# A change to a kernel

A Trainium2 kernel in raw Bass. Each change is traced through the code before it is run; then its result is given, and at the end why.

## The inputs

From the reference program:

~~~python
D_MODEL = 2048
BATCH = 1
SEQ = 256
DEPTH = 1
CHUNK = 64
HEAD_DIM = 128
EPS = 1e-6
A_HEADS = D_MODEL // HEAD_DIM
A_LEFT_CHUNKS = 8
A_BAND = (A_LEFT_CHUNKS + 1) * CHUNK
A_MAX_REL = 128
A_WIDTH = A_HEADS * HEAD_DIM
B_HEADS = D_MODEL // (2 * HEAD_DIM)
B_QK_WIDTH = B_HEADS * 2 * HEAD_DIM
B_V_WIDTH = B_HEADS * 2 * HEAD_DIM
Q_BLOCK = 128
C_WIDTH = D_MODEL
C_GROUPS = 16
CONV_K = 3
N_BRANCH = 3
D_FF = 4 * D_MODEL
IN_COLS = 3 * A_WIDTH + 2 * B_QK_WIDTH + B_V_WIDTH + 3 * C_WIDTH
kernel_name = "chunk_causal_hybrid_gated_trunk"
_drawn_inputs = setup_inputs
def setup_inputs(seed: int = 0) -> dict:
    key = jax.random.key(seed)
    ks = jax.random.split(key, 24)
    f32 = jnp.float32
    def nrm(k, shape, scale):
        return jax.random.normal(k, shape, f32) * scale
    D = D_MODEL
    return {
        "x": nrm(ks[0], (BATCH, SEQ, D), 1.0),
        "norm1_g": 1.0 + nrm(ks[1], (DEPTH, D), 0.02),
        "w_in": nrm(ks[2], (DEPTH, D, IN_COLS), D ** -0.5),
        "w_gate": nrm(ks[3], (DEPTH, D, N_BRANCH * D), D ** -0.5),
        "b_gate": nrm(ks[4], (DEPTH, N_BRANCH * D), 0.01),
        "a_qn_g": 1.0 + nrm(ks[5], (DEPTH, HEAD_DIM), 0.02),
        "a_kn_g": 1.0 + nrm(ks[6], (DEPTH, HEAD_DIM), 0.02),
        "a_rel_bias": nrm(ks[7], (DEPTH, A_HEADS, 2 * A_MAX_REL + 1), 0.1),
        "b_qn_g": 1.0 + nrm(ks[8], (DEPTH, HEAD_DIM), 0.02),
        "b_kn_g": 1.0 + nrm(ks[9], (DEPTH, HEAD_DIM), 0.02),
        "b_lq1": nrm(ks[10], (DEPTH, HEAD_DIM), 0.1),
        "b_lk1": nrm(ks[11], (DEPTH, HEAD_DIM), 0.1),
        "b_lq2": nrm(ks[12], (DEPTH, HEAD_DIM), 0.1),
        "b_lk2": nrm(ks[13], (DEPTH, HEAD_DIM), 0.1),
        "b_subln_g": 1.0 + nrm(ks[14], (DEPTH, 2 * HEAD_DIM), 0.02),
        "c_conv_w": nrm(ks[15], (DEPTH, CONV_K, C_WIDTH), CONV_K ** -0.5),
        "w_o": nrm(ks[16], (DEPTH, D, D), D ** -0.5),
        "norm2_g": 1.0 + nrm(ks[17], (DEPTH, D), 0.02),
        "w_mlp1": nrm(ks[18], (DEPTH, D, D_FF), D ** -0.5),
        "w_mlp2": nrm(ks[19], (DEPTH, D_FF, D), D_FF ** -0.5),
    }
def setup_inputs(seed=0):
    import zlib
    import numpy as np
    out = dict(_drawn_inputs(seed))
    spreads = {}
    factors = {'b_gate': 8.0,
     'a_qn_g': 8.0,
     'a_kn_g': 8.0,
     'a_rel_bias': 8.0,
     'b_qn_g': 6.439,
     'b_kn_g': 6.013,
     'b_subln_g': 7.569,
     'norm2_g': 3.45}
    for name, (base, spread) in spreads.items():
        noise = np.random.default_rng([zlib.crc32(name.encode()), seed]).standard_normal(out[name].shape)
        drawn = base * np.exp(spread * noise) if base else spread * noise
        out[name] = __import__('jax').numpy.asarray(drawn.astype(out[name].dtype))
    for name, factor in factors.items():
        out[name] = (out[name] * factor).astype(out[name].dtype)
    return out
~~~

## The kernel

This version passes the check below. Parts that the changes do not touch are left out, as marked.

~~~python
import math
from contextlib import ExitStack
import concourse.bass as bass
from concourse import mybir
def build_trunk(nc, x, norm1_g, w_in, w_gate, b_gate, a_qn_g, a_kn_g, a_rel_bias, b_qn_g, b_kn_g,
                b_lq1, b_lk1, b_lq2, b_lk2, b_subln_g, c_conv_w, w_o, norm2_g, w_mlp1, w_mlp2, out):
    F32, F32R = mybir.dt.float32, mybir.dt.float32r
    ALU, ACT, AX = mybir.AluOpType, mybir.ActivationFunctionType, mybir.AxisListType
    MUL, ADD, SUB = ALU.mult, ALU.add, ALU.subtract
    P = 128
    D = x.shape[2]
    NB = x.shape[1] // P
    T = NB * P
    N = 512
    KT = D // P
    STEPS = KT // 2
    HD = 128
    GROUPS = D // N
    NC = 12
    MAPS = N // HD
    KT4 = N // P
# ... lines 22 to 24 left out
    EXT = 384
# ... lines 26 to 29 left out
    RAW, RING = 4, 4
    AHEAD = RING - 1
    QUARTERS = w_mlp1.shape[2] // D
    WO0 = GROUPS * NC
    MLP0 = WO0 + GROUPS
    MC = 2 * GROUPS
    K_A, Q_A, V_A, G_A, K_B, Q_B, V_B, G_B, C_G, X_C, B_G, G_C = range(NC)
    PARTS = {K_A: (w_in, D), Q_A: (w_in, 0), V_A: (w_in, 2 * D), G_A: (w_gate, 0),
             K_B: (w_in, 4 * D), Q_B: (w_in, 3 * D), V_B: (w_in, 5 * D), G_B: (w_gate, D),
             C_G: (w_in, 7 * D), X_C: (w_in, 8 * D), B_G: (w_in, 6 * D), G_C: (w_gate, 2 * D)}
    def by_ktile(w):
        return w[0].rearrange("(k p) n -> p k n", p=P)
    ctx = ExitStack()
    with ctx:
        def sb(name, shape, dt=F32):
            return ctx.enter_context(nc.sbuf_tensor(name, shape, dt))
        def sem(name):
            return ctx.enter_context(nc.semaphore(name))
        act_in = sb("act_in", [P, 2, KT, T], F32R)
        act_mid = sb("act_mid", [P, 2, KT, T], F32R)
        raw = sb("raw", [P, RAW, 4, N])
        w_hi = sb("w_hi", [P, RING, 2, N], F32R)
        w_lo = sb("w_lo", [P, RING, 2, N], F32R)
        resid = sb("resid", [P, NB, D])
        kbuf = sb("kbuf", [P, NB, N])
        qbuf = sb("qbuf", [P, NB, N])
        vbuf = sb("vbuf", [P, NB, N])
# ... lines 57 to 63 stand in the diff
        conv_w = sb("conv_w", [P, 3, N])
        gate_b = sb("gate_b", [P, 3, N])
# ... lines 66 to 72 stand in the diff
        lam_v = vbuf[:, 0, :].rearrange("p (v d) -> p v d", v=4)
        lam2 = sb("lam2", [P, 2])
        lam_e = sb("lam_e", [P, 2])
        neg_lam = sb("neg_lam", [P, 1])
        ss_x = sb("ss_x", [P, NB, 4])
        ss_h = sb("ss_h", [P, NB, 4])
# ... lines 79 to 94 left out
        rel_ext = nc.dram_tensor("rel_ext", (D // HD, EXT), F32, kind="Internal")
        acc = [ctx.enter_context(nc.psum_tensor(f"acc{p}", [P, NB, N], F32)) for p in range(2)]
        side = [ctx.enter_context(nc.psum_tensor(f"side{p}", [P, 2 * N], F32)) for p in range(2)]
        s3 = sbuf_s[:, :].rearrange("p (m k) -> p m k", m=MAPS)
        scratch = sbuf_s[:, 0:NB * N]
        scratch2 = scratch.rearrange("p (b n) -> p b n", b=NB)
# ... lines 101 to 107 stand in the diff
        step_done = sem("step_done")
        acc_read = [sem(f"acc_read{p}") for p in range(2)]
# ... lines 110 to 116 stand in the diff
        rel_stored = sem("rel_stored")
        rel_loaded = sem("rel_loaded")
# ... lines 119 to 131 stand in the diff
        rx_done = sem("rx_done")
        kq_gain_done = sem("kq_gain_done")
# ... lines 134 to 143 left out
        k_hi = sem("k_hi")
        q_hi = sem("q_hi")
# ... lines 146 to 160 left out
        taps_done = sem("taps_done")
        tap_sum = sem("tap_sum")
# ... lines 163 to 169 stand in the diff
        rh_done = sem("rh_done")
        hid_squared = sem("hid_squared")
# ... lines 172 to 174 left out
        SIDE = [["kT_a", "scores_a", "pT_a", "kT_b", "scores_b", "pT_b", "mixT"],
                ["qT_a", "scores_a", "pT_a", "out_a", "qT_b", "scores_b", "out_b"]]
        FIRST_SIDE = GROUPS // 2
        def side_no(p, g, name):
            return g * len(SIDE[p]) + (FIRST_SIDE + SIDE[p].index(name) + 1)
        H2_SIDE = FIRST_SIDE + GROUPS * len(SIDE[0])
# ... lines 181 to 183 left out
        def read_no(chunk):
            return chunk // 2 + 1
# ... lines 186 to 189 left out
        def _(sp):
            def column(g, col=0):
                return g * N + col if isinstance(g, int) else (g + 1) * N + (col - N)
            def load_weights(w, chunk, n0):
                for q in range(RAW):
                    sp.wait_ge(lo_ready, (chunk - 1) * STEPS + 2 * q + 2)
                    sp.dma_start(raw[:, q, :, :], by_ktile(w)[:, 4 * q:4 * q + 4, bass.ds(n0, N)]) \
                        .then_inc(raw_full[q], 16)
            def load_down(w, chunk, f, n):
                wk = w[0].rearrange("(k p) n -> p k n", p=P)
                for q in range(RAW):
                    sp.wait_ge(lo_ready, (chunk - 1) * STEPS + 2 * q + 2)
                    sp.dma_start(raw[:, q, :, :], wk[:, bass.ds(f * KT + 4 * q, 4), n * N:(n + 1) * N]) \
                        .then_inc(raw_full[q], 16)
            def load_group_constants(g):
                first = isinstance(g, int) and g == 0
                if first:
                    sp.wait_ge(rel_stored, 16)
                else:
                    sp.wait_ge(side_read[1], side_no(1, g - 1, "scores_a"))
# ... lines 210 to 212 left out
                if not first:
                    sp.wait_ge(conv_done, g + 1)
                taps = c_conv_w[0, :, bass.ds(column(g), N)]
                sp.dma_start(conv_w[:, :, :], taps.partition_broadcast(P)).then_inc(taps_in, 16)
                if not first:
                    sp.wait_ge(gate_done, g * 3)
                bias = b_gate[0, :].rearrange("(j n) -> j n", j=3)[:, bass.ds(column(g), N)]
                sp.dma_start(gate_b[:, :, :], bias.partition_broadcast(P)).then_inc(gateb_in, 16)
            def group_chunks(g, chunks):
                for c in chunks:
                    if c == 1 and not (isinstance(g, int) and g == 0):
                        load_group_constants(g)
                    w, col = PARTS[c]
                    load_weights(w, chunk_of(g, c), column(g, col))
            xr = x[0].rearrange("(b p) d -> p b d", p=P)
            w, col = PARTS[0]
# ... lines 229 to 237 stand in the diff
                group_chunks(i, range(2, NC))
                group_chunks(i + 1, range(2))
# ... lines 240 to 248 stand in the diff
                for n in range(GROUPS):
                    load_down(w_mlp2, f * MC + (MLP0 + GROUPS + n), f, n)
            with sp.Fori(0, QUARTERS) as f:
                quarter(f)
            outr = out[0].rearrange("(b p) d -> p b d", p=P)
            for n in range(GROUPS):
                last = MLP0 + QUARTERS * MC - GROUPS + n
                sp.wait_ge(acc_read[last % 2], read_no(last))
                sp.dma_start(outr[:, :, n * N:(n + 1) * N], resid[:, :, n * N:(n + 1) * N]) \
                    .then_inc(stored, 16)
            sp.wait_ge(stored, 16 * GROUPS)
        @block.tensor
        def _(pe):
            def product(o, left, right, start=True, stop=True):
                nc.tensor.matmul(o, left[0], right[0], start=start, stop=False)
                nc.tensor.matmul(o, left[0], right[1], start=False, stop=False)
                return nc.tensor.matmul(o, left[1], right[0], start=False, stop=stop)
            def transpose_tile(pair, src):
                for t in range(KT4):
                    for b in range(NB):
                        last = nc.tensor.transpose(side[pair][:, t * T + b * P:t * T + (b + 1) * P],
                                                   src[:, b, t * P:(t + 1) * P], ident[:, :])
                return last
            def step(chunk, parity, s, act):
                pe.wait_ge(lo_ready, chunk * STEPS + (s + 1))
# ... lines 274 to 281 left out
            def free_acc(g, per, c):
                pe.wait_ge(acc_read[c % 2], acc_no(g, per, c) - 1)
            def start_side(pair, no):
                pe.wait_ge(side_read[pair], no - 1)
            def transpose_keys(g, c):
                no = side_no(0, g, "kT_a" if c == K_A else "kT_b")
# ... lines 288 to 293 left out
                last.then_inc(side_full[0], 1)
            def transpose_queries(g, c):
                no = side_no(1, g, "qT_a" if c == Q_A else "qT_b")
                start_side(1, no)
                pe.wait_ge(acc_read[c % 2], acc_no(g, NC, c))
                for m in range(MAPS):
                    for b in range(NB):
                        last = nc.tensor.transpose(side[1][:, m * T + b * P:m * T + (b + 1) * P],
                                                   qbuf[:, b, m * HD:(m + 1) * HD], ident[:, :])
                last.then_inc(side_full[1], 1)
            def scores(g, br):
# ... lines 305 to 316 stand in the diff
                pe.wait_ge(exp_done, g * 2 + 1)
                for t in list(range(8, 12)) + list(range(8)):
                    m, part = t // 3, t % 3
                    o = side[t // 8][:, (t % 8) * P:(t % 8 + 1) * P]
                    last = nc.tensor.transpose(o, s3[:, m, part * P:(part + 1) * P], ident[:, :])
                    if t == 11:
                        last.then_inc(side_full[1], 1)
                last.then_inc(side_full[0], 1)
            def transpose_probs_b(g):
                start_side(0, side_no(0, g, "pT_b"))
                pe.wait_ge(comb_done, g + 1)
                for t in range(6):
                    m, part = 2 * (t // 3), t % 3
                    last = nc.tensor.transpose(side[0][:, t * P:(t + 1) * P],
                                               s3[:, m, part * P:(part + 1) * P], ident[:, :])
                last.then_inc(side_full[0], 1)
            def values(g, br, heads, width):
                start_side(1, side_no(1, g, "out_" + br))
                pe.wait_ge(side_read[0], side_no(0, g, "pT_" + br))
                c = V_A if br == "a" else V_B
                pe.wait_ge(acc_read[c % 2], acc_no(g, NC, c))
                for h in range(heads):
                    cols = slice(h * width, (h + 1) * width)
# ... lines 340 to 345 left out
                last.then_inc(side_full[1], 1)
            def transpose_mix(g):
                start_side(0, side_no(0, g, "mixT"))
                pe.wait_ge(mix_done, g + 1)
                transpose_tile(0, mix).then_inc(side_full[0], 1)
            def group_chunks(g, chunks):
                first = isinstance(g, int) and g == 0
                for c in chunks:
                    for s in range(STEPS):
                        if s == 0 and not (first and c < 2):
                            free_acc(g, NC, c)
                        if (c, s) == (0, 5) and not first:
                            transpose_mix(g - 1)
                        elif (c, s) == (1, 5):
                            transpose_keys(g, K_A)
                        elif (c, s) == (2, 2):
                            transpose_queries(g, Q_A)
                        elif (c, s) == (3, 0):
                            scores(g, "a")
                        elif (c, s) == (4, 1):
                            transpose_probs_a(g)
                        elif (c, s) == (4, 5):
                            values(g, "a", MAPS, HD)
                        elif (c, s) == (5, 5):
                            transpose_keys(g, K_B)
                        elif (c, s) == (6, 2):
                            transpose_queries(g, Q_B)
                        elif (c, s) == (7, 0):
                            scores(g, "b")
                        elif (c, s) == (8, 1):
                            transpose_probs_b(g)
                        elif (c, s) == (8, 4):
                            values(g, "b", MAPS // 2, 2 * HD)
                        if first and c == 0:
                            if s % 2 == 0:
                                pe.wait_ge(side_read[s // 2 % 2], s // 4 + 1)
                            if s == 1:
                                transpose_x(1)
                            elif s == 2:
                                transpose_x(2)
                            elif s == 4:
                                transpose_x(3)
                        step(chunk_of(g, c), c % 2, s, act_in)
# ... lines 389 to 407 stand in the diff
                        free_acc(0, 2, WO0 + n)
                        if n == 0:
                            pe.wait_ge(side_read[0], side_no(0, GROUPS - 2, "mixT"))
                    if (n, s) == (0, 5):
                        transpose_mix(GROUPS - 1)
                    if (n, s) == (0, 6):
                        pe.wait_ge(side_read[0], side_no(0, GROUPS - 1, "mixT"))
# ... lines 415 to 417 left out
            def transpose_hidden(f, j):
                start_side(0, f * GROUPS + (HID_SIDE + j + 1))
                pe.wait_ge(acc_read[j % 2], f * (MC // 2) + read_no(MLP0 + j))
                transpose_tile(0, qbuf).then_inc(side_full[0], 1)
            def quarter_chunks(f, chunks):
                first = isinstance(f, int) and f == 0
                for j in chunks:
                    for s in range(STEPS):
                        if s == 0:
                            pe.wait_ge(acc_read[j % 2], f * (MC // 2) + (MLP0 + j) // 2)
                        if first and j == 0:
                            if s == 0:
                                pe.wait_ge(side_read[0], H2_SIDE + GROUPS - 1)
                            elif s == 3:
                                transpose_h2(GROUPS - 1)
                            elif s == 6:
                                pe.wait_ge(side_read[0], H2_SIDE + GROUPS)
                        if 1 <= j <= GROUPS and s == 2:
                            transpose_hidden(f, j - 1)
                        if j == GROUPS and s == 0:
                            pe.wait_ge(side_read[0], f * GROUPS + (HID_SIDE + GROUPS - 1))
                        if j == GROUPS and s == 6:
                            pe.wait_ge(side_read[0], f * GROUPS + (HID_SIDE + GROUPS))
# ... lines 441 to 445 left out
            quarter_chunks(QUARTERS - 1, range(1, MC))
        @block.scalar
# ... lines 448 to 454 stand in the diff
                                     ACT.Copy).then_inc(hi_ready, 1)
            def result_of(chunk):
                act.wait_ge(step_done, chunk * STEPS + STEPS)
            def evacuate(g, c, dst):
                result_of(chunk_of(g, c))
                nc.scalar.activation(dst[:, 0, :], acc[c % 2][:, 0, :], ACT.Copy, scale=r_x[:, 0:1])
                nc.scalar.activation(dst[:, 1, :], acc[c % 2][:, 1, :], ACT.Copy, scale=r_x[:, 1:2]) \
                    .then_inc(acc_read[c % 2], 1)
# ... lines 463 to 474 stand in the diff
                cols = slice(0, T) if b == 1 else slice(T, T + P)
                for m in range(MAPS):
                    i = b * MAPS + m
                    last = nc.scalar.activation(s3[:, m, cols], s3[:, m, cols], ACT.Exp,
# ... lines 479 to 481 left out
            def gate(g, c):
                act.wait_ge(acc_read[c % 2], acc_no(g, NC, c))
                nc.scalar.activation(gbuf[:, :, :], gbuf[:, :, :], ACT.Sigmoid).then_inc(gate_done, 1)
            def probs_out(g, br, tiles):
                act.wait_ge(side_full[0], side_no(0, g, "pT_" + br))
                nc.scalar.activation(pT[:, 0:tiles, :],
                                     side[0][:, 0:tiles * P].rearrange("p (t k) -> p t k", k=P),
                                     ACT.Copy).then_inc(side_read[0], 1)
            def square_sums_b(g):
                act.wait_ge(side_full[1], side_no(1, g, "out_b"))
                act.wait_ge(rsum_done, g * 2 + 2)
                for b in range(NB):
                    for h in range(2):
                        i = 2 * b + h
                        m = MAPS * b + 2 * h
                        cols = slice(b * N + h * 2 * HD, b * N + (h + 1) * 2 * HD)
                        last = nc.scalar.activation(scratch[:, cols], side[1][:, cols], ACT.Square,
                                                    scale=r_sum[:, m:m + 1],
                                                    accum_out=ss_b[:, i:i + 1])
                last.then_inc(ssb_done, 1)
            def shift_u(g):
                act.wait_ge(acc_read[X_C % 2], acc_no(g, NC, X_C))
                act.wait_ge(zero_rows, g + 1)
# ... lines 505 to 510 stand in the diff
                                     side[pair][:, :].rearrange("p (t k) -> p t k", t=KT4),
                                     ACT.Copy).then_inc(act_hi, 1)
            def group_chunks(g, chunks):
                first = isinstance(g, int) and g == 0
                for c in chunks:
                    for s in range(STEPS):
# ... lines 517 to 530 stand in the diff
                            if s == 1:
                                gate(g - 1, G_C)
                            elif s == 5:
                                split_high(0, side_no(0, g - 1, "mixT"), act_mid, g - 1)
# ... lines 535 to 550 left out
                        elif (c, s) == (4, 2):
                            act.wait_ge(conv_done, g + 1)
# ... lines 553 to 573 left out
                        elif (c, s) == (9, 0):
                            evacuate(g, C_G, kbuf)
# ... lines 576 to 590 stand in the diff
            group_chunks(0, [0])
            act.wait_ge(lam_sum, 1)
# ... lines 593 to 595 left out
            group_chunks(0, [1])
# ... lines 597 to 600 left out
            def x1_squares(n):
                act.wait_ge(acc_read[n % 2], read_no(WO0 + n))
# ... lines 603 to 608 left out
            for n in range(GROUPS):
                for s in range(STEPS):
                    round_weights(WO0 + n, s + AHEAD)
                    if (n, s) == (0, 1):
                        gate(GROUPS - 1, G_C)
                    elif (n, s) == (0, 5):
                        split_high(0, side_no(0, GROUPS - 1, "mixT"), act_mid, GROUPS - 1)
# ... lines 616 to 622 stand in the diff
                    last = nc.scalar.activation(qbuf[:, b, :], acc[j % 2][:, b, :], ACT.Relu,
                                                scale=r_h[:, b:b + 1])
                last.then_inc(acc_read[j % 2], 1)
            def square_hidden(f, j):
                act.wait_ge(side_full[0], f * GROUPS + (HID_SIDE + j + 1))
                nc.scalar.activation(kbuf[:, :, :], side[0][:, :].rearrange("p (b n) -> p b n", b=NB),
                                     ACT.Square).then_inc(hid_squared, 1)
            def hidden_high(f, j):
                act.wait_ge(hid_squared, f * GROUPS + (j + 1))
                nc.scalar.activation(act_mid[:, 0, j * KT4:(j + 1) * KT4, :],
                                     kbuf[:, :, :].rearrange("p b (t k) -> p (b t) k", k=T),
                                     ACT.Copy).then_inc(act_hi, 1)
            def quarter_chunks(f, chunks, last_quarter=False):
                first = isinstance(f, int) and f == 0
                for j in chunks:
                    for s in range(STEPS):
                        if not (last_quarter and j == MC - 1 and s + AHEAD >= STEPS):
                            round_weights(f * MC + (MLP0 + j), s + AHEAD)
                        if first and j == 0:
# ... lines 642 to 648 stand in the diff
                            elif s == 3:
                                square_hidden(f, j - 1)
# ... lines 651 to 658 left out
        def _(dve):
            def low_weights(chunk, i, reuse=True):
                q, half = i % STEPS // 2, i % 2
                dve.wait_ge(hi_ready, chunk * STEPS + (i + 1))
                if reuse:
                    dve.wait_ge(step_done, chunk * STEPS + (i - RING + 1))
                nc.vector.tensor_tensor(w_lo[:, i % RING, :, :], raw[:, q, 2 * half:2 * half + 2, :],
                                        w_hi[:, i % RING, :, :].bitcast(F32), SUB).then_inc(lo_ready, 1)
            def result_of(chunk):
                dve.wait_ge(step_done, chunk * STEPS + STEPS)
# ... lines 669 to 675 left out
            def keys_low(g, br):
                i = "ab".index(br)
                dve.wait_ge(side_full[0], side_no(0, g, "kT_" + br))
                dve.wait_ge(k_hi, g * 2 + (i + 1))
                nc.vector.scalar_tensor_tensor(
                    out=kT[:, 1, :, :], in0=side[0][:, :].rearrange("p (m t) -> p m t", m=MAPS),
                    scalar=kq_gain[:, i:i + 1], in1=kT[:, 0, :, :].bitcast(F32), op0=MUL, op1=SUB) \
# ... lines 683 to 691 stand in the diff
                    if br == "a":
                        dve.wait_ge(rel_ready, g + 1)
                pair, width = (0, T) if b == 1 else (1, P)
                dve.wait_ge(side_full[pair], side_no(pair, g, "scores_" + br))
                for m in range(MAPS):
# ... lines 697 to 705 left out
                last.then_inc(side_read[pair], 1)
            def row_max(g, br):
                dve.wait_ge(side_read[1], side_no(1, g, "scores_" + br))
# ... lines 709 to 716 left out
            def difference(g):
# ... lines 718 to 720 left out
                nc.vector.scalar_tensor_tensor(out=lam_ratio[:, :], in0=pairs[:, :, 0],
                                               scalar=neg_lam[:, 0:1], in1=rpairs[:, :, 1],
                                               op0=MUL, op1=MUL).then_inc(ratio_done, 1)
                dve.wait_ge(ratio_done, g + 1)
                for b in range(NB):
                    cols = slice(0, T) if b == 1 else slice(T, T + P)
# ... lines 727 to 732 left out
            def gate_sum(g, c, j):
# ... lines 734 to 739 left out
                last.then_inc(acc_read[c % 2], 1)
            def probs_out_a(g):
                dve.wait_ge(side_full[1], side_no(1, g, "pT_a"))
                nc.vector.tensor_copy(pT[:, 8:12, :], side[1][:, 0:N].rearrange("p (t k) -> p t k", k=P)) \
                    .then_inc(side_read[1], 1)
            def out_a(g, b):
                if b == 0:
                    dve.wait_ge(side_full[1], side_no(1, g, "out_a"))
                    dve.wait_ge(gate_done, g * 3 + 1)
                    dve.wait_ge(rsum_done, g * 2 + 1)
                for m in range(MAPS):
                    cols = slice(m * HD, (m + 1) * HD)
# ... lines 752 to 755 left out
                if b == 1:
                    last.then_inc(side_read[1], 1)
# ... lines 758 to 761 left out
            def out_b(g):
                dve.wait_ge(rstdb_done, g + 1)
                first_sums = r_sum[:, :].rearrange("p (i two) -> p i two", two=2)[:, :, 0]
                nc.vector.tensor_tensor(coef_b[:, :], first_sums, r_b[:, :], MUL).then_inc(coefb_done, 1)
                dve.wait_ge(coefb_done, g + 1)
                for b in range(NB):
                    for h in range(2):
                        i = 2 * b + h
                        cols = slice(b * N + h * 2 * HD, b * N + (h + 1) * 2 * HD)
# ... lines 771 to 773 left out
                last.then_inc(side_read[1], 1)
            def times(g, c, dst):
# ... lines 776 to 780 left out
                last.then_inc(acc_read[c % 2], 1)
            def add_c(g):
                dve.wait_ge(gate_done, g * 3 + 3)
                dve.wait_ge(acc_read[B_G % 2], acc_no(g, NC, B_G))
                nc.vector.tensor_tensor(kbuf[:, :, :], kbuf[:, :, :], gbuf[:, :, :], MUL) \
                    .then_inc(gated_c, 1)
                dve.wait_ge(gated_c, g + 1)
# ... lines 788 to 793 stand in the diff
                tiles = bass.ds(n * KT4, KT4)
                nc.vector.tensor_tensor(dst[:, 1, tiles, :],
                                        side[pair][:, :].rearrange("p (t k) -> p t k", t=KT4),
                                        dst[:, 0, tiles, :].bitcast(F32), SUB).then_inc(side_read[pair], 1)
            def group_chunks(g, chunks):
                first = isinstance(g, int) and g == 0
                for c in chunks:
# ... lines 801 to 817 stand in the diff
                                mean_squares_x()
                            elif s == 7:
                                lambda_products()
# ... lines 821 to 849 left out
                        elif (c, s) == (4, 2):
                            dve.wait_ge(conv_done, g + 1)
# ... lines 852 to 879 left out
                        elif (c, s) == (10, 0):
                            dve.wait_ge(acc_read[C_G % 2], acc_no(g, NC, C_G))
                            times(g, X_C, kbuf)
# ... lines 883 to 896 stand in the diff
                dve.wait_ge(ssx_done, 1)
                nc.vector.tensor_scalar(ms_x[:, :], ms_x[:, :], 1.0 / D, EPS, MUL, ADD).then_inc(msx_done, 1)
            def extend_rel_rows():
                dve.wait_ge(rel_in, 16)
                nc.vector.tensor_copy(rel_rows[:, REL:EXT],
                                      rel_rows[:, REL - 1:REL].to_broadcast([D // HD, EXT - REL])) \
                    .then_inc(rel_rows_done, 1)
            def prepare_gains():
                dve.wait_ge(small_in, 16 * 10)
                for i in range(2):
# ... lines 907 to 913 stand in the diff
                for i in range(2):
                    nc.vector.tensor_tensor(lam_v[:, 2 * i, :], lam_v[:, 2 * i, :], lam_v[:, 2 * i + 1, :],
                                            MUL).then_inc(lam_prod, 1)
                dve.wait_ge(lam_prod, 2)
                nc.vector.tensor_reduce(lam2[:, :], lam_v[:, 0:4:2, :], AX.X, ADD).then_inc(lam_sum, 1)
            def negative_lambda():
                dve.wait_ge(lam_exp, 1)
                nc.vector.tensor_tensor(neg_lam[:, :], lam_e[:, 1:2], lam_e[:, 0:1], SUB) \
                    .then_inc(lam_diff, 1)
# ... lines 923 to 933 stand in the diff
            dve.wait_ge(conv_done, 1)
            dve.wait_ge(mask_ready, 1)
            with dve.Fori(0, GROUPS - 1) as i:
                group_chunks(i, range(2, NC))
                group_chunks(i + 1, range(2))
            group_chunks(GROUPS - 1, range(2, NC))
            def add_residual(chunk, parity, n):
                result_of(chunk)
# ... lines 942 to 955 stand in the diff
                    low_weights(WO0 + n, s + AHEAD)
                    if n == 0:
# ... lines 958 to 961 left out
                            add_c(GROUPS - 1)
                        elif s == 5:
# ... lines 964 to 975 stand in the diff
                    for s in range(STEPS):
                        if not (last_quarter and j == MC - 1 and s + AHEAD >= STEPS):
                            low_weights(f * MC + (MLP0 + j), s + AHEAD)
# ... lines 979 to 986 stand in the diff
                                    .then_inc(ssh_done, 1)
                                dve.wait_ge(ssh_done, 1)
# ... lines 989 to 995 stand in the diff
                            dve.wait_ge(act_hi, f * GROUPS + (HI0 + GROUPS + j))
                            tiles = slice((j - 1) * KT4, j * KT4)
                            nc.vector.tensor_tensor(
                                act_mid[:, 1, tiles, :],
                                kbuf[:, :, :].rearrange("p b (t k) -> p (b t) k", k=T),
                                act_mid[:, 0, tiles, :].bitcast(F32), SUB).then_inc(side_read[0], 1)
# ... lines 1002 to 1010 left out
        def _(pool):
            nc.gpsimd.memset(ident[:, :], 0.0).then_inc(ident_set, 1)
# ... lines 1013 to 1018 left out
            nc.gpsimd.memset(mask[0:CHUNK, T - CHUNK:T], NEG).then_inc(mask_ready, 1)
# ... lines 1020 to 1023 left out
            pool.dma_start(rel_rows[:, 0:REL], a_rel_bias[0]).then_inc(rel_in, 16)
# ... lines 1025 to 1027 left out
            for i, v in enumerate((b_lq1, b_lk1, b_lq2, b_lk2)):
                pool.dma_start(lam_v[:, i, :], v[0, :].partition_broadcast(P)).then_inc(small_in, 16)
# ... lines 1030 to 1033 left out
            pool.dma_start(rel_ext.ap(), rel_rows[:, :]).then_inc(rel_stored, 16)
            pool.wait_ge(msx_done, 1)
            rsqrt(r_x[:, :], ms_x[:, :], NB).then_inc(rx_done, 1)
            def square(g, c, src, e):
                pool.wait_ge(acc_read[c % 2], acc_no(g, NC, c))
                nc.gpsimd.tensor_tensor(scratch2, src[:, :, :], src[:, :, :], MUL).then_inc(sq_done, 1)
# ... lines 1040 to 1111 left out
~~~

## The check

Each version is built for the chip and then run in the instruction-level simulator with its race detector on. The run must end, and the outputs must be finite and agree with the reference within bounds. A version can fail by a data race, a semaphore race, a deadlock, NaN or inf, wrong values, a read of memory that it has not written, or a refusal by the build. The simulator fills memory that was never written with NaN and refuses most reads of bytes that still belong to an earlier tile.

## Change 1, to the kernel above

~~~diff
--- before.py
+++ after.py
@@ -57,7 +57,9 @@
         gbuf = sb("gbuf", [P, NB, N])
         mix = sb("mix", [P, NB, N])
         kT = act_mid[:, :, KT - MAPS:KT, :]
-        qT = sb("qT", [P, 2, MAPS, T], F32R)
+        qT = sb("qT", [P, 2, MAPS, P], F32R)
+        kT0 = sb("kT0", [P, MAPS, P])
+        qT0 = sb("qT0", [P, MAPS, P])
         sbuf_s = sb("scores", [P, MAPS * 3 * P])
         pbuf = sb("pbuf", [P, 4 * N])
         rel = sb("rel", [P, MAPS, 2 * P])
@@ -66,7 +68,9 @@
         sub_g = sb("sub_g", [P, 2, 2 * HD])
         mask = sb("mask", [P, 2 * P])
         ident = sb("ident", [P, P])
-        rel_rows = sb("rel_rows", [D // HD, EXT])
+        norm_rows = pbuf[0:2 * KT, 0:P]
+        norm_g = sb("norm_g", [P, 2, KT])
+        rel_rows = gbuf[0:D // HD, 0, 0:EXT]
         gains = sb("gains", [P, 4])
         kq_gain = sb("kq_gain", [P, 2])
         neg_half = sb("neg_half", [P, 8])
@@ -101,7 +105,6 @@
         pT = pbuf[:, 0:12 * P].rearrange("p (t k) -> p t k", t=12)
         u1 = pbuf[:, 0:NB * N].rearrange("p (b n) -> p b n", b=NB)
         u2 = pbuf[:, NB * N:2 * NB * N].rearrange("p (b n) -> p b n", b=NB)
-        scaled = [mix, gbuf]
         raw_full = [sem(f"raw_full{q}") for q in range(RAW)]
         hi_ready = sem("hi_ready")
         lo_ready = sem("lo_ready")
@@ -110,7 +113,11 @@
         side_full = [sem(f"side_full{p}") for p in range(2)]
         side_read = [sem(f"side_read{p}") for p in range(2)]
         act_hi = sem("act_hi")
+        first_raw = sem("first_raw")
         x_in = [sem(f"x_in{n}") for n in range(GROUPS)]
+        norm_in = sem("norm_in")
+        norm_turned = sem("norm_turned")
+        norm_ready = sem("norm_ready")
         small_in = sem("small_in")
         rel_in = sem("rel_in")
         rel_rows_done = sem("rel_rows_done")
@@ -119,13 +126,11 @@
         rel_ready = sem("rel_ready")
         taps_in = sem("taps_in")
         gateb_in = sem("gateb_in")
-        gain2_in = sem("gain2_in")
         ident_set = sem("ident_set")
         ident_ready = sem("ident_ready")
         mask_set = sem("mask_set")
         mask_ready = sem("mask_ready")
         half_ready = sem("half_ready")
-        x_scaled = sem("x_scaled")
         x_squared = sem("x_squared")
         ssx_done = sem("ssx_done")
         msx_done = sem("msx_done")
@@ -163,7 +168,6 @@
         conv_done = sem("conv_done")
         gated_c = sem("gated_c")
         mix_done = sem("mix_done")
-        x1_scaled = sem("x1_scaled")
         x1_squared = sem("x1_squared")
         ssh_done = sem("ssh_done")
         msh_done = sem("msh_done")
@@ -229,9 +233,14 @@
             for n in range(GROUPS):
                 cols = slice(n * N, (n + 1) * N)
                 sp.dma_start(resid[:, :, cols], xr[:, :, cols]).then_inc(x_in[n], 16)
-                sp.dma_start(pbuf[:, cols], norm1_g[0, cols].partition_broadcast(P)).then_inc(x_in[n], 16)
-                sp.dma_start(raw[:, n, :, :], by_ktile(w)[:, 4 * n:4 * n + 4, col:col + N]) \
-                    .then_inc(raw_full[n], 16)
+                if n == 0:
+                    sp.dma_start(raw[:, 0, 0:2, :], by_ktile(w)[:, 0:2, col:col + N]) \
+                        .then_inc(first_raw, 16)
+                    sp.dma_start(raw[:, 0, 2:4, :], by_ktile(w)[:, 2:4, col:col + N]) \
+                        .then_inc(raw_full[0], 16)
+                else:
+                    sp.dma_start(raw[:, n, :, :], by_ktile(w)[:, 4 * n:4 * n + 4, col:col + N]) \
+                        .then_inc(raw_full[n], 16)
             group_chunks(0, [1])
             load_group_constants(0)
             with sp.Fori(0, GROUPS - 1) as i:
@@ -240,9 +249,6 @@
             group_chunks(GROUPS - 1, range(2, NC))
             for n in range(GROUPS):
                 load_weights(w_o, WO0 + n, n * N)
-                if n == 0:
-                    sp.wait_ge(conv_done, GROUPS + 1)
-                    sp.dma_start(pbuf[:, :], norm2_g[0, :].partition_broadcast(P)).then_inc(gain2_in, 16)
             def quarter(f):
                 for j in range(GROUPS):
                     load_weights(w_mlp1, f * MC + (MLP0 + j), f * D + j * N)
@@ -305,12 +311,14 @@
                 name = "scores_" + br
                 pe.wait_ge(side_read[0], side_no(0, g, "kT_" + br))
                 pe.wait_ge(side_read[1], side_no(1, g, "qT_" + br))
-                for pair, queries, width in ((0, slice(P, T), T), (1, slice(0, P), P)):
-                    for m in range(MAPS):
-                        last = product(side[pair][:, m * width:(m + 1) * width],
-                                       [qT[:, part, m, queries] for part in range(2)],
-                                       [kT[:, part, m, 0:width] for part in range(2)])
-                    last.then_inc(side_full[pair], 1)
+                for m in range(MAPS):
+                    last = product(side[0][:, m * T:(m + 1) * T], [qT[:, part, m, :] for part in range(2)],
+                                   [kT[:, part, m, :] for part in range(2)])
+                last.then_inc(side_full[0], 1)
+                for m in range(MAPS):
+                    last = nc.tensor.matmul(side[1][:, m * P:(m + 1) * P], qT0[:, m, :], kT0[:, m, :],
+                                            start=True, stop=True)
+                last.then_inc(side_full[1], 1)
             def transpose_probs_a(g):
                 start_side(1, side_no(1, g, "pT_a"))
                 start_side(0, side_no(0, g, "pT_a"))
@@ -389,19 +397,24 @@
             def transpose_x(n):
                 if n >= 2:
                     start_side(n % 2, n // 2 + 1)
-                pe.wait_ge(x_scaled, n + 1)
-                transpose_tile(n % 2, scaled[n % 2]).then_inc(side_full[n % 2], 1)
+                pe.wait_ge(x_in[n], 16)
+                transpose_tile(n % 2, resid[:, :, n * N:(n + 1) * N]).then_inc(side_full[n % 2], 1)
             pe.wait_ge(ident_ready, 1)
+            pe.wait_ge(norm_in, 32)
+            nc.tensor.transpose(acc[1][:, 0, 0:2 * KT], norm_rows, ident[0:2 * KT, 0:2 * KT]) \
+                .then_inc(norm_turned, 1)
             transpose_x(0)
-            group_chunks(0, range(2))
+            group_chunks(0, [0])
+            pe.wait_ge(norm_ready, 1)
+            group_chunks(0, [1])
             with pe.Fori(0, GROUPS - 1) as i:
                 group_chunks(i, range(2, NC))
                 group_chunks(i + 1, range(2))
             group_chunks(GROUPS - 1, range(2, NC))
             def transpose_h2(n):
                 start_side(0, H2_SIDE + n + 1)
-                pe.wait_ge(x1_scaled, n + 1)
-                transpose_tile(0, gbuf).then_inc(side_full[0], 1)
+                pe.wait_ge(acc_read[n % 2], read_no(WO0 + n))
+                transpose_tile(0, resid[:, :, n * N:(n + 1) * N]).then_inc(side_full[0], 1)
             for n in range(GROUPS):
                 for s in range(STEPS):
                     if s == 0:
@@ -448,7 +461,10 @@
         def _(act):
             def round_weights(chunk, i, reuse=True):
                 q, half = i % STEPS // 2, i % 2
-                act.wait_ge(raw_full[q], (chunk + i // STEPS) * 16 + 16)
+                if reuse or i > 0:
+                    act.wait_ge(raw_full[q], (chunk + i // STEPS) * 16 + 16)
+                else:
+                    act.wait_ge(first_raw, 16)
                 if reuse:
                     act.wait_ge(step_done, chunk * STEPS + (i - RING + 1))
                 nc.scalar.activation(w_hi[:, i % RING, :, :], raw[:, q, 2 * half:2 * half + 2, :],
@@ -463,12 +479,14 @@
             def keys_out(g, br):
                 act.wait_ge(side_full[0], side_no(0, g, "kT_" + br))
                 i = "ab".index(br)
-                nc.scalar.activation(kT[:, 0, :, :], side[0][:, :].rearrange("p (m t) -> p m t", m=MAPS),
-                                     ACT.Copy, scale=kq_gain[:, i:i + 1]).then_inc(k_hi, 1)
+                keys = side[0][:, :].rearrange("p (m t) -> p m t", m=MAPS)
+                nc.scalar.activation(kT0[:, :, :], keys[:, :, 0:P], ACT.Copy, scale=kq_gain[:, i:i + 1])
+                nc.scalar.activation(kT[:, 0, :, :], keys, ACT.Copy, scale=kq_gain[:, i:i + 1]) \
+                    .then_inc(k_hi, 1)
             def queries_out(g, br):
                 act.wait_ge(side_full[1], side_no(1, g, "qT_" + br))
-                nc.scalar.activation(qT[:, 0, :, :], side[1][:, :].rearrange("p (m t) -> p m t", m=MAPS),
-                                     ACT.Copy).then_inc(q_hi, 1)
+                queries = side[1][:, :].rearrange("p (m t) -> p m t", m=MAPS)
+                nc.scalar.activation(qT[:, 0, :, :], queries[:, :, P:T], ACT.Copy).then_inc(q_hi, 1)
             def exponentials(g, br, b):
                 if b == 1:
                     act.wait_ge(max_done, g * 2 + ("ab".index(br) + 1))
@@ -505,6 +523,13 @@
                 for d, dst in ((1, u1), (2, u2)):
                     act.dma_start(dst[d:P, :, :], kbuf[0:P - d, :, :]).then_inc(shifted, 16)
                     act.dma_start(dst[0:d, 1, :], kbuf[P - d:P, 0, :]).then_inc(shifted, 16)
+            def split_high_scaled(pair, no, n, norm):
+                act.wait_ge(side_full[pair], no)
+                for t in range(KT4):
+                    k = n * KT4 + t
+                    last = nc.scalar.activation(act_in[:, 0, k, :], side[pair][:, t * T:(t + 1) * T],
+                                                ACT.Copy, scale=norm_g[:, norm, k:k + 1])
+                last.then_inc(act_hi, 1)
             def split_high(pair, no, dst, n):
                 act.wait_ge(side_full[pair], no)
                 nc.scalar.activation(dst[:, 0, bass.ds(n * KT4, KT4), :],
@@ -517,14 +542,14 @@
                         round_weights(chunk_of(g, c), s + AHEAD, reuse=not (first and c == 0 and s == 0))
                         if c == 0 and first:
                             if s == 1:
-                                split_high(1, 1, act_in, 1)
+                                split_high_scaled(1, 1, 1, 0)
                                 x_squares(1)
                             elif s == 2:
-                                split_high(0, 2, act_in, 2)
+                                split_high_scaled(0, 2, 2, 0)
                             elif s == 3:
                                 x_squares(2)
                             elif s == 4:
-                                split_high(1, 2, act_in, 3)
+                                split_high_scaled(1, 2, 3, 0)
                             elif s == 5:
                                 x_squares(3)
                         if c == 0 and not first:
@@ -576,15 +601,19 @@
                         elif (c, s) == (10, 1):
                             shift_u(g)
             def x_squares(n):
-                act.wait_ge(x_in[n], 32)
+                act.wait_ge(x_in[n], 16)
                 if n > 0:
                     act.wait_ge(x_squared, n)
                 for b in range(NB):
                     last = nc.scalar.activation(scratch2[:, b, :], resid[:, b, n * N:(n + 1) * N],
                                                 ACT.Square, accum_out=ss_x[:, b, n:n + 1])
                 last.then_inc(x_squared, 1)
+            for i, v in enumerate((norm1_g, norm2_g)):
+                act.dma_start(norm_rows[i * KT:(i + 1) * KT, :], v[0, :].rearrange("(k p) -> k p", p=P)) \
+                    .then_inc(norm_in, 16)
+            act.wait_ge(norm_ready, 1)
+            split_high_scaled(0, 1, 0, 0)
             round_weights(0, 0, reuse=False)
-            split_high(0, 1, act_in, 0)
             round_weights(0, 1, reuse=False)
             x_squares(0)
             round_weights(0, 2, reuse=False)
@@ -616,7 +645,7 @@
                     elif n > 0 and s == 1:
                         x1_squares(n - 1)
                     elif n > 0 and s == 3:
-                        split_high(0, H2_SIDE + n, act_in, n - 1)
+                        split_high_scaled(0, H2_SIDE + n, n - 1, 1)
             def relu_out(f, j):
                 result_of(f * MC + (MLP0 + j))
                 for b in range(NB):
@@ -642,7 +671,7 @@
                             if s == 1:
                                 x1_squares(GROUPS - 1)
                             elif s == 3:
-                                split_high(0, H2_SIDE + GROUPS, act_in, GROUPS - 1)
+                                split_high_scaled(0, H2_SIDE + GROUPS, GROUPS - 1, 1)
                         if 1 <= j <= GROUPS:
                             if s == 0:
                                 relu_out(f, j - 1)
@@ -683,9 +712,11 @@
                     .then_inc(side_read[0], 1)
             def queries_low(g, br):
                 dve.wait_ge(side_full[1], side_no(1, g, "qT_" + br))
+                queries = side[1][:, :].rearrange("p (m t) -> p m t", m=MAPS)
                 dve.wait_ge(q_hi, g * 2 + ("ab".index(br) + 1))
-                nc.vector.tensor_tensor(qT[:, 1, :, :], side[1][:, :].rearrange("p (m t) -> p m t", m=MAPS),
-                                        qT[:, 0, :, :].bitcast(F32), SUB).then_inc(side_read[1], 1)
+                nc.vector.tensor_copy(qT0[:, :, :], queries[:, :, 0:P])
+                nc.vector.tensor_tensor(qT[:, 1, :, :], queries[:, :, P:T], qT[:, 0, :, :].bitcast(F32),
+                                        SUB).then_inc(side_read[1], 1)
             def biased_scores(g, br, b):
                 if b == 1:
                     dve.wait_ge(rstd_done, g * 4 + (2 if br == "a" else 4))
@@ -788,6 +819,16 @@
                 dve.wait_ge(mixb_done, g + 1)
                 nc.vector.tensor_tensor(mix[:, :, :], mix[:, :, :], kbuf[:, :, :], ADD) \
                     .then_inc(mix_done, 1)
+            def split_low_scaled(pair, no, hi_no, n, norm):
+                dve.wait_ge(side_full[pair], no)
+                dve.wait_ge(act_hi, hi_no)
+                for t in range(KT4):
+                    k = n * KT4 + t
+                    last = nc.vector.scalar_tensor_tensor(
+                        out=act_in[:, 1, k, :], in0=side[pair][:, t * T:(t + 1) * T],
+                        scalar=norm_g[:, norm, k:k + 1], in1=act_in[:, 0, k, :].bitcast(F32),
+                        op0=MUL, op1=SUB)
+                last.then_inc(side_read[pair], 1)
             def split_low(pair, no, hi_no, dst, n):
                 dve.wait_ge(side_full[pair], no)
                 dve.wait_ge(act_hi, hi_no)
@@ -801,17 +842,14 @@
                     for s in range(STEPS):
                         low_weights(chunk_of(g, c), s + AHEAD, reuse=not (first and c == 0 and s == 0))
                         if c == 0 and first:
-                            if s == 0:
-                                scale_x(2)
-                            elif s == 1:
-                                split_low(1, 1, 2, act_in, 1)
+                            if s == 1:
+                                split_low_scaled(1, 1, 2, 1, 0)
                             elif s == 2:
-                                scale_x(3)
-                                split_low(0, 2, 3, act_in, 2)
+                                split_low_scaled(0, 2, 3, 2, 0)
                             elif s == 3:
                                 extend_rel_rows()
                             elif s == 4:
-                                split_low(1, 2, 4, act_in, 3)
+                                split_low_scaled(1, 2, 4, 3, 0)
                             elif s == 5:
                                 prepare_gains()
                             elif s == 6:
@@ -883,14 +921,6 @@
                         elif (c, s) == (11, 0):
                             dve.wait_ge(conv_done, g + 2)
                             times(g, B_G, kbuf)
-            def scale_x(n):
-                dve.wait_ge(x_in[n], 32)
-                if n >= 2:
-                    dve.wait_ge(side_full[n % 2], n // 2)
-                for b in range(NB):
-                    last = nc.vector.tensor_tensor(scaled[n % 2][:, b, :], resid[:, b, n * N:(n + 1) * N],
-                                                   pbuf[:, n * N:(n + 1) * N], MUL)
-                last.then_inc(x_scaled, 1)
             def mean_squares_x():
                 dve.wait_ge(x_squared, GROUPS)
                 nc.vector.tensor_reduce(ms_x[:, :], ss_x[:, :, :], AX.X, ADD).then_inc(ssx_done, 1)
@@ -907,7 +937,6 @@
                     nc.vector.scalar_tensor_tensor(out=kq_gain[:, i:i + 1], in0=gains[:, 2 * i:2 * i + 1],
                                                    scalar=SCALE, in1=gains[:, 2 * i + 1:2 * i + 2],
                                                    op0=MUL, op1=MUL).then_inc(kq_gain_done, 1)
-                dve.wait_ge(x_scaled, GROUPS)
                 nc.vector.tensor_scalar(sub_g[:, :, :], sub_g[:, :, :], 1.0 - LAMBDA_INIT, None, MUL) \
                     .then_inc(conv_done, 1)
             def lambda_products():
@@ -923,11 +952,13 @@
                 dve.wait_ge(lam_diff, 1)
                 nc.vector.tensor_scalar(neg_lam[:, :], neg_lam[:, :], LAMBDA_INIT, None, SUB) \
                     .then_inc(lam_done, 1)
-            scale_x(0)
+            dve.wait_ge(norm_turned, 1)
+            nc.vector.tensor_copy(norm_g[:, :, :].rearrange("p i k -> p (i k)"), acc[1][:, 0, 0:2 * KT]) \
+                .then_inc(norm_ready, 1)
+            dve.wait_ge(norm_ready, 1)
+            split_low_scaled(0, 1, 1, 0, 0)
             low_weights(0, 0, reuse=False)
-            split_low(0, 1, 1, act_in, 0)
             low_weights(0, 1, reuse=False)
-            scale_x(1)
             low_weights(0, 2, reuse=False)
             group_chunks(0, range(2))
             dve.wait_ge(lam_done, 1)
@@ -942,14 +973,6 @@
                 cols = slice(n * N, (n + 1) * N)
                 nc.vector.tensor_tensor(resid[:, :, cols], acc[parity][:, :, :], resid[:, :, cols], ADD) \
                     .then_inc(acc_read[parity], 1)
-            def scale_x1(n):
-                dve.wait_ge(acc_read[n % 2], read_no(WO0 + n))
-                if n > 0:
-                    dve.wait_ge(side_full[0], H2_SIDE + n)
-                for b in range(NB):
-                    last = nc.vector.tensor_tensor(gbuf[:, b, :], resid[:, b, n * N:(n + 1) * N],
-                                                   pbuf[:, n * N:(n + 1) * N], MUL)
-                last.then_inc(x1_scaled, 1)
             HI0 = 2 * GROUPS
             for n in range(GROUPS):
                 for s in range(STEPS):
@@ -964,12 +987,8 @@
                             split_low(0, side_no(0, GROUPS - 1, "mixT"), HI0, act_mid, GROUPS - 1)
                     elif s == 0:
                         add_residual(WO0 + n - 1, (n - 1) % 2, n - 1)
-                    elif s == 1:
-                        if n == 1:
-                            dve.wait_ge(gain2_in, 16)
-                        scale_x1(n - 1)
                     elif s == 4:
-                        split_low(0, H2_SIDE + n, HI0 + n, act_in, n - 1)
+                        split_low_scaled(0, H2_SIDE + n, HI0 + n, n - 1, 1)
             def quarter_chunks(f, chunks, last_quarter=False):
                 first = isinstance(f, int) and f == 0
                 for j in chunks:
@@ -979,8 +998,6 @@
                         if first and j == 0:
                             if s == 0:
                                 add_residual(MLP0 - 1, 1, GROUPS - 1)
-                            elif s == 1:
-                                scale_x1(GROUPS - 1)
                             elif s == 3:
                                 dve.wait_ge(x1_squared, GROUPS)
                                 nc.vector.tensor_reduce(ms_h[:, :], ss_h[:, :, :], AX.X, ADD) \
@@ -989,7 +1006,7 @@
                                 nc.vector.tensor_scalar(ms_h[:, :], ms_h[:, :], 1.0 / D, EPS, MUL, ADD) \
                                     .then_inc(msh_done, 1)
                             elif s == 4:
-                                split_low(0, H2_SIDE + GROUPS, HI0 + GROUPS, act_in, GROUPS - 1)
+                                split_low_scaled(0, H2_SIDE + GROUPS, HI0 + GROUPS, GROUPS - 1, 1)
                         elif j == 0 and s == 0:
                             add_residual(f * MC + (MLP0 - 1), 1, GROUPS - 1)
                         if 1 <= j <= GROUPS and s == 4:
~~~

### Trace

**1. Hunks in order.**
- Buffers: `qT` halves to `[P, 2, MAPS, P]`; `kT0` and `qT0` are new F32 tensors; `norm_rows` views `pbuf[0:32, 0:128]`; `norm_g` is new; `rel_rows` becomes a view of `gbuf[0:16, 0, 0:384]`; `scaled` goes.
- Semaphores: adds `first_raw`, `norm_in`, `norm_turned`, `norm_ready`; drops `gain2_in`, `x_scaled`, `x1_scaled`.
- SP: the norm1 and norm2 broadcasts go, and the first raw quarter is split in two DMAs.
- PE: scores use `kT0`/`qT0` for side[1]; x and h2 are transposed straight from `resid`; the norm rows are transposed into `acc[1]`.
- ACT: `round_weights` start case, `keys_out`, `queries_out`, `split_high_scaled`, norm loads, new prologue order.
- DVE: `queries_low`, `split_low_scaled`, `scale_x` and `scale_x1` removed, the `x_scaled` wait removed, norm copy.

**2. Space.** `qT` falls from 8192 to 4096 bytes per partition, and `kT0` plus `qT0` add 2048 each, so that is level. `norm_g` adds 128 and `rel_rows` frees 1536. The total falls, and the net semaphore growth is one.

**3. Prologue cycle?**
- PE waits Pool's `ident_ready`, then `norm_in` 32 (two ACT DMAs of 16), transposes, increments `norm_turned`, then `transpose_x(0)` waits `x_in[0]` 16.
- DVE waits `norm_turned` 1, copies, increments `norm_ready`, and waits on it itself, which orders its own later scalar reads.
- ACT issues its DMAs before `act.wait_ge(norm_ready, 1)`, then waits `side_full[0]` 1, writes tiles 0..3 and makes `act_hi` 1.
- DVE's `split_low_scaled(0, 1, 1, 0, 0)` waits exactly those and makes `side_read[0]` 1; then `low_weights(0, 0)` waits `hi_ready` 1, which ACT reaches next.

No arrow points back, so the prologue drains.

**4. Norm transpose operands.** The input is [32, 128], the identity [32, 32], the output `acc[1][:, 0, 0:32]` is [128, 32], all F32. Row `i*16+k`, column p holds `v[k*128+p]`, so `norm_g[p, i, k]` is the gain of feature k*128+p. Both row blocks are written by DMA before the read. Could chunk 1 overwrite `acc[1]` during the DVE copy? Chunk 0 uses `acc[0]`, and `pe.wait_ge(norm_ready, 1)` stands before `group_chunks(0, [1])`. The x transposes go to side banks, so no bank is shared with the copy.

**5. First trips of chunk 0.**
- s=0: PE waits `side_read[0]` 1 and runs step 0.
- s=1: PE runs `transpose_x(1)` into untouched side[1]. ACT's `round_weights(0, 4)` waits `step_done` 1, already coming, then the split waits `side_full[1]` 1 and makes `act_hi` 2. DVE waits (1, 1, 2).
- s=2: `transpose_x(2)` start_side(0, 2) needs `side_read[0]` 1; PE's own gate at s=2 needs `side_read[1]` 1. ACT and DVE use (0, 2), hi 3.
- s=4: `transpose_x(3)` needs `side_read[1]` 1; the split uses (1, 2), hi 4; the s=6 gate needs `side_read[1]` 2.

The numbers agree. Tile t of `transpose_tile` lies at columns t*T, which is the slice `split_high_scaled` reads with k = n*4+t. Scaling after the transpose equals scaling before it.

**6. `x_in`.** One DMA now increments each. Every printed wait, in `transpose_x` and `x_squares`, is 16. The only waits of 32 printed were in the replaced lines.

**7. Raw split.** i=0 with reuse False waits `first_raw` and reads `raw[:, 0, 0:2]`. i=1 waits `raw_full[0]` 16 and reads 2:4. i=3 reads quarter 1, on `raw_full[1]`. i=8 wants `raw_full[0]` 32. Can the chunk 1 load's increments mix with the first load's? It waits `lo_ready` 2, which follows `hi_ready` 2, so ACT had already seen `first_raw` 16 and `raw_full[0]` 16. Counts cannot mix and both halves have been consumed.

**8. Scores.**
- Side[0] took queries P:T over 256 keys; `qT` now holds only P:T, from `queries[:, :, P:T]`, with matching [128, 4, 128] shapes. Side[1] took queries 0:P over keys 0:P, now in `qT0` and `kT0`; the gain is in `kT0`, as it was in `kT`.
- Both operands are F32 with 128 moving columns and fp32 PSUM output, which is legal. Each of four products has start and stop in turn, so the clearing of a bank's bits hits no open group.
- Visibility: `kT0` is written before the activation that increments `k_hi`; ACT is strict FIFO. `keys_low` waits `k_hi` and raises `side_read[0]`, which `scores` waits on. `qT0` is copied before the instruction that raises `side_read[1]`.
- Collision on side[1]? DVE's copy stands after the `q_hi` wait, so ACT's read is over.
- Rewriting: branch b's `keys_out` waits `side_full[0]` for `kT_b`, which PE issues after branch a's scores; the queries take the same path on pair 1. Matmuls complete in program order, so the old reads are done.

**9. `rel_rows` inside `gbuf`.** Pool's DMA fills columns 0:257, DVE fills 257:384, and a DMA reads them to `rel_ext`. The two old early writers of this region, `scale_x(1)` and `scale_x(3)`, are gone. The next writer is `gate_sum` for chunk 3. It is partly left out, but it comes behind printed order: `biased_scores(0, "a", 1)` waits `rel_ready`, and SP loads `rel` and `gate_b` only after `sp.wait_ge(rel_stored, 16)`. A gate sum using `gate_b` cannot precede the end of the store, and its wait on `gateb_in` is on an unseen line.

**10. `norm_rows` inside `pbuf`.** Later writers include `probs_out` and `probs_out_a`, behind `side_full` counts PE raises long after the norm transpose. The removed `x_scaled` wait in `prepare_gains` guarded broadcast gains that no longer exist. `conv_done` keeps its count of one there, so waits of g+1 still fit.

**11. h2 path.** For n=0, `transpose_h2` waits `acc_read[0]` at `read_no(48)` = 25, raised by `add_residual(48, 0, 0)` at DVE's (1, 0). n=3 waits `acc_read[1]` at 51//2+1 = 26, raised at MLP j=0, s=0. PE calls the last at s=3, and DVE needs only `step_done` of chunk 51, so no loop forms. `H2_SIDE` is 2+28 = 30, and splits use 31..34 with `act_hi` 9..12, as eight earlier high splits imply. Later residual additions wait for `step_done` of down-projection chunks, issued on PE after every h2 transpose, so `resid` is not overwritten under a read. `act_in` was last read by chunk 47, earlier on PE than `side_full[0]` 31.

**12. Operands of `split_low_scaled`.** There is one PSUM tensor, one SBUF tensor and one [P, 1] SBUF scalar, with SBUF output; the Trainium skill's page "PSUM — Partial Sum Buffer" allows one tensor input from PSUM. ACT's copy with a pointer scale already serves `evacuate`. DVE reads after `act_hi`, so the two engines do not meet in a side bank.

**13. Weighing.** No fault was met. The riskiest access is the reuse of `gbuf` for `rel_rows`, closed by `sp.wait_ge(rel_stored, 16)` ahead of the `gate_b` load, with part of `gate_sum` unseen. Next is `acc[1]`, closed by `pe.wait_ge(norm_ready, 1)`. The forecast is that the version builds, ends and agrees.

Verdict before the run: it passes the check (chance of passing: 86 in 100).

### Result

The version passed the check.

## Why change 1 passed

A near version failed with a data race:

~~~text
PsumBankConflict: PSUM bank conflict (core 0): DVE READ(side1) and the earlier Activation READ(side1) both use PSUM bank 6, partitions 0-31, and nothing orders them: the earlier instruction is Activation instruction #57 and engine DVE is only synchronized with Activation instructions through #56.
Prior Instruction I-6660 : ACT Activation wait:S[side_full1]>=R[Activation_tmp_6657] out=[dt.float32r@qT_set:[[1024, 128], [1, 512]]] in=[dt.float32@side1_set+128:[[1024, 128], [256, 4], [1, 128]], 0, 1, 0] func=ActivationFunctionType.Copy  update:S[q_hi]++1
[cut]
~~~

From that version to this one:

~~~diff
--- before.py
+++ after.py
@@ -714,6 +714,6 @@
                 dve.wait_ge(side_full[1], side_no(1, g, "qT_" + br))
                 queries = side[1][:, :].rearrange("p (m t) -> p m t", m=MAPS)
+                dve.wait_ge(q_hi, g * 2 + ("ab".index(br) + 1))
                 nc.vector.tensor_copy(qT0[:, :, :], queries[:, :, 0:P])
-                dve.wait_ge(q_hi, g * 2 + ("ab".index(br) + 1))
                 nc.vector.tensor_tensor(qT[:, 1, :, :], queries[:, :, P:T], qT[:, 0, :, :].bitcast(F32),
                                         SUB).then_inc(side_read[1], 1)
~~~

The tightest place is `queries_low`. ACT's `queries_out` reads `queries[:, :, P:T]` from side[1]. DVE now has two reads of side[1]: a `tensor_copy` of `queries[:, :, 0:P]` into `qT0`, then the subtraction.

The copy needs nothing from `qT`, so its data does not require the `q_hi` wait. Its banks do. Per partition, side[1] is 1024 fp32 in two 512-column banks. Each 256-column head has both halves in one bank, so ACT and DVE share banks although their columns are disjoint. `dve.wait_ge(q_hi, ...)` stands before the copy, and ACT's activation raises `q_hi`, so ACT's read has completed when DVE starts.

The near version put that wait after the copy, leaving only the `side_full[1]` wait ahead of it. Its message names DVE READ(side1) against ACT I-6660, whose input starts at side1+128 and which updates `q_hi`: bank 6, partitions 0-31. DVE was synchronized through Activation #56, not #57.

The deciding rule is in the message and the Trainium skill's page "PSUM — Partial Sum Buffer": two engines may not access one bank and quadrant at once, reads against reads included. By that page the unordered version risks a collision error and wrong data on the chip as well (not run).

The trace in hindsight. The forecast was right. Step 8 decided it: "DVE's copy stands after the `q_hi` wait, so ACT's read is over" is the order whose removal failed.

One step is incomplete: step 10 names only `probs_out` and `probs_out_a` as later writers of `pbuf`, but `shift_u` also writes it by DMA through `u1` and `u2`. Its conclusion holds, because ACT issues those DMAs at (10, 1), after the first group's `probs_out`. Recounted: space 8192 against 4096 + 2048 + 2048; `H2_SIDE` 2 + 28 = 30; `act_hi` 9..12; `read_no` 25 and 26 all hold.

Step 13 ranked the `gbuf` reuse and `acc[1]` as riskiest and left side[1] out of its ranking. Step 9 rested partly on left-out lines of `gate_sum`, as it said. Step 11's "last read by chunk 47" also leans on left-out lines. The pass settles both doubts for the simulator only.

To carry over. When an engine gains a read of a PSUM tile that another engine also reads, check that a completion wait orders the two reads by bank and quadrant, even where their columns are disjoint and no data passes between them.
